# A change to a kernel

A Trainium2 kernel in raw Bass. Each change is traced through the code before it is run; then its result is given, and at the end why.

## The inputs

From the reference program:

~~~python
D_MODEL = 1024
BATCH = 1
SEQ = 256
DEPTH = 2
BRANCH_WIDTH = 512
N_BRANCHES = 3
HEAD_DIM = 64
NSA_HEADS = BRANCH_WIDTH // HEAD_DIM
NSA_KV_GROUPS = 2
NSA_GROUP = NSA_HEADS // NSA_KV_GROUPS
NSA_WIDTH = NSA_HEADS * HEAD_DIM
CMP_LEN = 32
CMP_STRIDE = 16
SLC_BLOCK = 64
SLC_TOPN = 16
WINDOW = 512
CMP_HIDDEN = 256
Q_BLOCK = 128
CONV_WIDTH = BRANCH_WIDTH
CONV_K = 3
RET_HEADS = 4
RET_HEAD_DIM = BRANCH_WIDTH // RET_HEADS
RET_WIDTH = RET_HEADS * RET_HEAD_DIM
RET_CHUNK = 128
ROPE_BASE = 10000.0
D_FF = 3584
N_EXPERTS = 8
TOP_K = 2
N_DENSE = (DEPTH + 1) // 2
N_MOE = DEPTH // 2
LN_EPS = 1e-5
ALPHA = (2.0 * DEPTH) ** 0.25
BETA = (8.0 * DEPTH) ** -0.25
SPLIT_SIZES = (NSA_WIDTH, 6 * NSA_KV_GROUPS * HEAD_DIM, 3 * NSA_HEADS,
               CONV_WIDTH, CONV_WIDTH, CONV_WIDTH,
               RET_WIDTH, RET_WIDTH, RET_WIDTH, RET_WIDTH,
               N_BRANCHES * D_MODEL)
IN_COLS = sum(SPLIT_SIZES)
_drawn_inputs = setup_inputs
def setup_inputs(seed: int = 0) -> dict:
    key = jax.random.key(seed)
    ks = jax.random.split(key, 24)
    f32 = jnp.float32
    def nrm(k, shape, scale):
        return jax.random.normal(k, shape, f32) * scale
    L = DEPTH
    return {
        "x": nrm(ks[0], (BATCH, SEQ, D_MODEL), 1.0),
        "w_in": nrm(ks[1], (L, D_MODEL, IN_COLS), D_MODEL ** -0.5),
        "cmp_pos": nrm(ks[2], (L, 2, CMP_LEN, HEAD_DIM), 0.1),
        "cmp_w1": nrm(ks[3], (L, 2, CMP_LEN * HEAD_DIM, CMP_HIDDEN), (CMP_LEN * HEAD_DIM) ** -0.5),
        "cmp_b1": nrm(ks[4], (L, 2, CMP_HIDDEN), 0.01),
        "cmp_w2": nrm(ks[5], (L, 2, CMP_HIDDEN, HEAD_DIM), CMP_HIDDEN ** -0.5),
        "cmp_b2": nrm(ks[6], (L, 2, HEAD_DIM), 0.01),
        "conv_w": nrm(ks[7], (L, CONV_K, CONV_WIDTH), CONV_K ** -0.5),
        "ret_gn_g": 1.0 + nrm(ks[8], (L, RET_WIDTH), 0.01),
        "ret_gn_b": nrm(ks[9], (L, RET_WIDTH), 0.01),
        "w_br": nrm(ks[10], (L, N_BRANCHES, BRANCH_WIDTH, D_MODEL), BETA * BRANCH_WIDTH ** -0.5),
        "w_out": nrm(ks[11], (L, D_MODEL, D_MODEL), BETA * D_MODEL ** -0.5),
        "ln1_g": 1.0 + nrm(ks[12], (L, D_MODEL), 0.01),
        "ln1_b": nrm(ks[13], (L, D_MODEL), 0.01),
        "ln2_g": 1.0 + nrm(ks[14], (L, D_MODEL), 0.01),
        "ln2_b": nrm(ks[15], (L, D_MODEL), 0.01),
        "ffn_gate": nrm(ks[16], (N_DENSE, D_MODEL, D_FF), D_MODEL ** -0.5),
        "ffn_up": nrm(ks[17], (N_DENSE, D_MODEL, D_FF), D_MODEL ** -0.5),
        "ffn_down": nrm(ks[18], (N_DENSE, D_FF, D_MODEL), BETA * D_FF ** -0.5),
        "moe_router": nrm(ks[19], (N_MOE, D_MODEL, N_EXPERTS), D_MODEL ** -0.5),
        "moe_gate": nrm(ks[20], (N_MOE, N_EXPERTS, D_MODEL, D_FF), D_MODEL ** -0.5),
        "moe_up": nrm(ks[21], (N_MOE, N_EXPERTS, D_MODEL, D_FF), D_MODEL ** -0.5),
        "moe_down": nrm(ks[22], (N_MOE, N_EXPERTS, D_FF, D_MODEL), BETA * D_FF ** -0.5),
    }
def setup_inputs(seed=0):
    import zlib
    import numpy as np
    out = dict(_drawn_inputs(seed))
    spreads = {}
    factors = {'cmp_pos': 8.0,
     'cmp_b1': 41.564,
     'cmp_b2': 37.054,
     'ret_gn_g': 34.754,
     'ret_gn_b': 33.178,
     'ln1_g': 2.925,
     'ln2_g': 3.163,
     'ln2_b': 2.989,
     'ln1_b': 4.248}
    for name, (base, spread) in spreads.items():
        noise = np.random.default_rng([zlib.crc32(name.encode()), seed]).standard_normal(out[name].shape)
        drawn = base * np.exp(spread * noise) if base else spread * noise
        out[name] = __import__('jax').numpy.asarray(drawn.astype(out[name].dtype))
    for name, factor in factors.items():
        out[name] = (out[name] * factor).astype(out[name].dtype)
    return out
~~~

## The kernel

This version passes the check below. Parts that the changes do not touch are left out, as marked.

~~~python
from contextlib import ExitStack
import numpy as np
import concourse.bass as bass
from concourse import mybir
F32 = mybir.dt.float32
F32R = mybir.dt.float32r
BF16 = mybir.dt.bfloat16
I32 = mybir.dt.int32
U32 = mybir.dt.uint32
ALU = mybir.AluOpType
ACT = mybir.ActivationFunctionType
AX_X = mybir.AxisListType.X
P = 128
D = 1024
T = 256
TT = T // P
L = 2
DK = D // P
WB = 512
DH = 64
NH = WB // DH
NG = 2
NR = NH // NG
CL, CS = 32, 16
NC = T // CS - 1
# ... lines 26 to 37 left out
SUB = 2048
MIX = 46
FFN = 6 * NB
LAYER = MIX + FFN
MOE0 = LAYER + MIX
RING = 3
RAW = 6
NEXT = (0, MIX, LAYER, MOE0)
NSUBS = MOE0 + NE * FFN
PA = (0, 1)
SB = 2
TB = 4
YB = 6
MB = 7
ZS, ZN = 82, NG * NC + 1
NORM_BANKS = (0, 1, 6, 7)
SCATTER = (YB, MB, TB, TB + 1)
# ... lines 55 to 59 left out
STEPS = []
for _qt in range(TT):
    STEPS += [("full", _qt, 0, 0), ("cmp", _qt, None, None), ("full", _qt, 0, 1), ("full", _qt, 1, 0),
              ("full", _qt, 1, 1)]
NS = len(STEPS)
# ... lines 65 to 68 left out
GROUP_ENDS = [j for j, s in enumerate(STEPS) if s[0] == "full" and s[3] == 1]
BRANCH0 = 24
OUT0 = 42
# ... lines 72 to 78 stand in the diff
B_W = B_TOK + 2 * TT
S_POS, S_B1, S_W2K, S_W2V, S_B2K, S_CONV, S_GNG, S_GNB, S_B2V = 0, 256, 260, 516, 644, 645, 657, 661, 665
S_W = S_B2V + DH
# ... lines 82 to 88 stand in the diff
    def mark(self, ins):
        ins.then_inc(self.sem, 1)
        self.n = self.n + 1
    def wait(self):
        self.eng.wait_ge(self.sem, self.n)
    def link(self, ins):
        self.mark(ins)
        self.wait()
def trunk(nc, wstream, x, consts, constb, small, ln, router, out):
    with ExitStack() as ctx:
        def sb(name, shape, dt=F32):
            return ctx.enter_context(nc.sbuf_tensor(name, shape, dt))
        def sem(name):
            return ctx.enter_context(nc.semaphore(name))
        raw = sb("raw", [P, RAW, SUB])
        w_hi = sb("w_hi", [P, RING, SUB], F32R)
        w_lo = sb("w_lo", [P, RING, SUB], F32R)
# ... lines 106 to 111 left out
        merged = sb("merged", [P, DK, T])
        qT = sb("qT", [P, NH // 2, T])
        kT = sb("kT", [P, 2, NG, T])
# ... lines 115 to 121 stand in the diff
        bufC = sb("bufC", [P, 4, T])
        rv = sb("rv", [P, TT, WB])
        rg = sb("rg", [P, 4, T])
        G = sb("G", [P, 4, T])
# ... lines 126 to 137 stand in the diff
        sm = sb("sm", [P, L, S_W])
        stat = sb("stat", [P, 64])
        bst = sb("bst", [P, 8, 6])
# ... lines 141 to 152 left out
        PS = ctx.enter_context(nc.psum_tensor("PS", [P, 8, 512], F32))
        ident = cst[:, C_ID:C_ID + P]
# ... lines 155 to 164 left out
        before = cb[:, B_LT:B_LT + P]
# ... lines 166 to 191 left out
        logits = PS[:, SB + 1:TB + 2:2, 0:2 * NE]
        landed = [sem(f"landed{i}") for i in range(RAW)]
        half_done, hi_done, lo_done = sem("half_done"), sem("hi_done"), sem("lo_done")
        part_hi, part_rdy, warm_rdy = sem("part_hi"), sem("part_rdy"), sem("warm_rdy")
        sub_used = sem("sub_used")
        half_unit = sem("half_unit")
        act_free, dve_free = sem("act_free"), sem("dve_free")
        const_in, lnp_in, wr_in, out_dma = (sem(n) for n in ("const_in", "lnp_in", "wr_in", "out_dma"))
# ... lines 200 to 206 stand in the diff
            sem(n) for n in ("hid_rdy", "ht_ps", "hbias_rdy", "hidT_rdy", "w2_ps", "kc_rdy"))
        s_ps, max_rdy, exp_rdy, prob_rdy, pt_ps, ptA_rdy, ptD_rdy, av_ps, yA_hi, yA_lo = (
            sem(n) for n in ("s_ps", "max_rdy", "exp_rdy", "prob_rdy", "pt_ps", "ptA_rdy", "ptD_rdy", "av_ps",
                             "yA_hi", "yA_lo"))
        yB_hi, yB_lo = sem("yB_hi"), sem("yB_lo")
        rs_ps, inn_rdy, ra_ps, gvar_rdy, gstd_rdy, on_rdy, rt_ps, tanh_rdy, yC_rdy, yC_hi, yC_lo = (
            sem(n) for n in ("rs_ps", "inn_rdy", "ra_ps", "gvar_rdy", "gstd_rdy", "on_rdy",
# ... lines 214 to 220 stand in the diff
            sem(n) for n in ("wr_hi_rdy", "wr_rdy", "log_ps", "cnt_in", "cnt_ps", "table_rdy", "wts_rdy", "pool_chain"))
        router_exp, router_exped = sem("router_exp"), sem("router_exped")
        pick_rdy, back_rdy, gather_ps, xe_hi_rdy, xe_rdy, bt_ps, bt_rdy = (
            sem(n) for n in ("pick_rdy", "back_rdy", "gather_ps", "xe_hi_rdy", "xe_rdy", "bt_ps", "bt_rdy"))
        rows_ps, rows_rdy, rows_out, rows_in = (sem(n) for n in ("rows_ps", "rows_rdy", "rows_out", "rows_in"))
        esilu_rdy, ehid_rdy, et_ps, ehT_hi, ehT_rdy, y_hi_rdy, y_rdy, scat_ps, acc_rdy = (
            sem(n) for n in ("esilu_rdy", "ehid_rdy", "et_ps", "ehT_hi", "ehT_rdy", "y_hi_rdy", "y_rdy", "scat_ps", "acc_rdy"))
        act_chain, dve_chain = sem("act_chain"), sem("dve_chain")
        block = ctx.enter_context(nc.Block())
        @block.sync
        def _(sp):
# ... lines 232 to 240 stand in the diff
                    sp.dma_start(sm[:, 0, 0:S_B1], small[0][:, 0:S_B1]).then_inc(pos_in, 16)
                if t == 3:
                    sp.dma_start(cst[:, P:C_W], consts[:, P:C_W]).then_inc(const_in, 16)
                    sp.dma_start(cstf, constb).then_inc(const_in, 16)
                    sp.dma_start(sm[:, 0, S_B1:S_W], small[0][:, S_B1:S_W]).then_inc(const_in, 16)
                    sp.dma_start(sm[:, 1, :], small[1]).then_inc(const_in, 16)
            rest = NSUBS - RAW
            def load(slot, src, index):
                sp.wait_ge(lo_done, index - RAW + 1)
                sp.dma_start(raw[:, slot], src).then_inc(landed[slot], 16)
            with sp.Fori(0, rest // RAW) as i:
# ... lines 252 to 256 left out
            sp.wait_ge(table_rdy, 2)
# ... lines 258 to 269 left out
        def _(pe):
# ... lines 271 to 317 left out
            def tm_block(outs, slot, lhs, ks, cols, first, final, at=0):
                for bank, tok, c0 in outs:
                    o = PS[:, bank, :]
                    for n, k in enumerate(ks):
                        lh, ll = lhs(k, tok)
                        w0 = (at + n) * cols + c0
                        wh, wl = w_hi[:, slot, w0:w0 + 512], w_lo[:, slot, w0:w0 + 512]
                        mm(o, lh, wh, start=(first and n == 0), stop=False)
                        mm(o, lh, wl, start=False, stop=False)
                        last = mm(o, ll, wh, start=False, stop=(final and n == len(ks) - 1))
                return last
            def last_pair(s, lhs, outs, ks, cols, b=None):
                for t in range(TT):
                    if t == 1 and b is not None:
                        for o in outs[2:]:
                            for n in range(2):
                                last = tm_block([o], (s + n) % RING, lhs, ks[n], cols, False, n == 1)
                                if o is outs[3]:
                                    last.then_inc(sub_used, 1)
                            if o is outs[2]:
                                last.then_inc(half_ps, 1)
                        break
                    for n in range(2):
                        if t == 0:
# ... lines 342 to 349 stand in the diff
                        last.then_inc(tok_ps, 1)
            def stay_busy(n):
                for _ in range(n):
                    mm(PS[:, SB, :], identb, cb[:, 0:512], start=True, stop=True)
            def to_features(n):
                for t in range(TT):
                    if n == 0:
                        if t == 0:
                            pe.wait_ge(id_in, 16)
                        else:
                            stay_busy(2)
# ... lines 361 to 373 left out
            def mixer(l):
# ... lines 375 to 380 left out
                def first_part(k):
                    if k % 2 == 0:
                        pe.wait_ge(part_rdy, k // 2 + 1)
                def proj(s, u):
                    if s == 0:
                        if l:
                            sub_ready(base)
                        first_unit(2 * l, PA[0], base % RING, None if l else first_part).then_inc(sub_used, 1)
# ... lines 389 to 391 left out
                    if u in TOKEN_UNITS:
                        tm_unit(PA[u % 2], (base + s) % RING, lambda: attention_between(s)).then_inc(sub_used, 1)
                        return
                    fm_unit(PA[u % 2], (base + s) % RING, (0,) if u == 5 else (0, 1), xT_hi, xT_lo, DK, 2 * P,
                            lambda: attention_between(s)).then_inc(sub_used, 1)
                def compress(s):
# ... lines 398 to 408 left out
                    last.then_inc(sub_used, 1)
                def gates_to_tokens():
                    pe.wait_ge(act_free, unit_count(NU - 1, "act") * l + unit_count(5, "act"))
                    for t in range(TT):
                        last = nc.tensor.transpose(PS[:, TB, t * 24:(t + 1) * 24], ngT[:, t * P:(t + 1) * P],
                                                   ident[0:24, 0:24])
                    last.then_inc(vt_ps, 1)
                def hidden_to_features():
                    pe.wait_ge(const_in, 16 * 4)
                    pe.wait_ge(hid_rdy, l + 1)
                    for n in range(4):
                        last = mm(PS[:, MB, n * ZN:(n + 1) * ZN], hid[0:ZS, n * P:(n + 1) * P], fold,
                                  start=True, stop=True)
                    last.then_inc(ht_ps, 1)
                def compressed_kv():
                    pe.wait_ge(hidT_rdy, l + 1)
                    for c in range(2):
# ... lines 426 to 438 stand in the diff
                def scores(j):
                    kind, qt, g, a = STEPS[j]
                    n = NS * l + j
# ... lines 442 to 444 left out
                    if kind == "cmp":
                        pe.wait_ge(kc_rdy, l + 1)
                        m = cmpb[:, qt, :].unsqueeze(1).broadcast_to([P, NH // 2, NC])
                        o = [PS[:, SB + par, 0:8 * NH].rearrange("p (i n) -> p i n", n=16)[:, :, 0:NC]
                             for par in range(2)]
                        for par in range(2):
# ... lines 451 to 456 left out
                    else:
                        w = (qt + 1) * P
                        m = maskb[:, P:2 * P].unsqueeze(1).broadcast_to([P, 2, P])
                        o = [PS[:, SB + par, :].rearrange("p (i k) -> p i k", i=2) for par in range(2)]
                        for par in range(2):
                            mm(o[par][:, :, qt * P:w], identb, m, start=True, stop=False, skip_group_check=True)
                        for i in range(2):
                            for par in range(2):
                                last = mm(o[par][:, i, 0:w], query(NR * g + 2 * i + par, qt),
                                          kT[par * DH:(par + 1) * DH, a, g, 0:w], start=False, stop=(i == 1),
                                          skip_group_check=True)
                    last.then_inc(s_ps, 1)
                def transposes(j):
# ... lines 470 to 478 stand in the diff
                                last = nc.tensor.transpose(PS[:, TB + kb, r * P:(r + 1) * P],
                                                           prob[:, r, kb * P:(kb + 1) * P], ident)
                    last.then_inc(pt_ps, 1)
                def weighted(j):
                    kind, qt, g, a = STEPS[j]
                    n = NS * l + j + 1
                    pe.wait_ge(ptA_rdy, n)
                    pe.wait_ge(ptD_rdy, second_banks(NS - 1) * l + second_banks(j))
                    if kind == "cmp":
                        return
                    if a == 0:
                        pe.wait_ge(yA_lo, len(GROUP_ENDS) * l + sum(e < j for e in GROUP_ENDS))
                    o = [PS[par * DH:(par + 1) * DH, YB, 0:2 * P] for par in range(2)]
                    for kb in range(qt + 1):
                        for par in range(2):
                            last = mm(o[par], V[:, a, kb, g * DH:(g + 1) * DH],
# ... lines 495 to 504 stand in the diff
                    if h >= 2:
                        pe.wait_ge(inn_rdy, RH * l + h - 1)
                    elif h == 0:
# ... lines 508 to 510 left out
                def ret_sums(h):
# ... lines 512 to 514 left out
                    b, cols = h % 2, slice(h * P, (h + 1) * P)
                    mm(PS[:, TB, cols], inn[:, b, 0:P], rv[:, 0, cols], start=True, stop=True)
# ... lines 517 to 527 left out
                def branch(s, b):
# ... lines 529 to 534 left out
                    for n in range(2):
# ... lines 536 to 540 left out
                        last.then_inc(half_unit if n == 0 else sub_used, 1)
                def project_out(s):
                    def lhs(k, t):
                        c = (k + 4) % DK
                        return act_hi[:, c, t * P:(t + 1) * P], act_lo[:, c, t * P:(t + 1) * P]
                    if s < OUT0 + 2:
# ... lines 547 to 549 left out
                        tm_block([(SB, 0, 0), (TB, 1, 0)], (base + s) % RING, lhs,
                                 range(4 * kh, 4 * kh + 4), 512, kh == 0, kh == 1).then_inc(sub_used, 1)
# ... lines 552 to 596 left out
            def dense():
                f0 = MIX
                def up(b, s, which, first=False):
                    banks = (0, 1) if which == "gate" else (6, 7)
                    for n in range(2):
                        sub_ready(s + n)
                        if first and which == "gate" and n == 0:
                            first_unit(1, banks[0], static[0] % RING).then_inc(sub_used, 1)
# ... lines 605 to 607 left out
                        fm_unit(banks[n], (static[0] + n) % RING, (0, 1), xT_hi, xT_lo, DK,
                                2 * P).then_inc(sub_used, 1)
                    static[0] += 2
                def down(b, s, first=False, final=False):
                    def lhs(k, t):
                        return act_hi[:, k, t * P:(t + 1) * P], act_lo[:, k, t * P:(t + 1) * P]
                    outs = [(SB + 2 * t + c, t, 512 * c) for t in range(TT) for c in range(2)]
# ... lines 615 to 617 left out
                    for n in range(2):
                        sub_ready(s + n)
                        pe.wait_ge(hT_rdy, 2 * b + n + 1)
                        tm_block(outs, (static[0] + n) % RING, lhs, (2 * n, 2 * n + 1), 1024, first and n == 0,
                                 False).then_inc(sub_used, 1)
# ... lines 623 to 642 left out
            def router_logits():
                router_high(1)
                for t in range(TT):
                    for k in range(DK):
                        if k % 4 == 0:
                            pe.wait_ge(xT_rdy, TT * 2 * 3 + 2 * t + k // 4 + 1)
# ... lines 649 to 655 stand in the diff
                mm(PS[:, 0, NE:2 * NE], before, m[1], start=True, stop=False)
# ... lines 657 to 663 stand in the diff
                for k in range(4 * half, 4 * half + 4):
                    for t in range(TT):
                        last = mm(PS[:, TB + k // 4, (k % 4) * P:(k % 4 + 1) * P], X[:, t, k * P:(k + 1) * P],
# ... lines 667 to 681 left out
            def experts():
# ... lines 683 to 692 left out
                def up_half(s, at, bank, n):
                    sub_ready(s)
                    tm_block([(bank, 0, 0)], at % RING, lhs_x, range(4 * n, 4 * n + 4), 512, n == 0,
                             n == 1).then_inc(sub_used, 1)
# ... lines 697 to 701 left out
                def down(n, s, at, first, final, lhs=lhs_h, ahead=False):
                    pe.wait_ge(ehT_rdy, n + 1)
                    for h in range(2):
# ... lines 705 to 707 left out
                        tm_block([(SB + c, 0, 512 * c) for c in range(2)], (at + h) % RING, lhs,
                                 (2 * h, 2 * h + 1), 1024, first and h == 0, final and h == 1).then_inc(sub_used, 1)
# ... lines 710 to 728 left out
                def scatter(i):
                    pe.wait_ge(bt_rdy, i + 1)
                    for n in range(4):
# ... lines 732 to 734 left out
                        o, to, of = PS[:, SCATTER[n], :], backT[:, t * P:(t + 1) * P], slice(c * 512, (c + 1) * 512)
                        mm(o, to, y_hi[:, of], start=True, stop=False)
                        mm(o, to, y_lo[:, of], start=False, stop=True).then_inc(scat_ps, 1)
# ... lines 738 to 766 left out
        def _(act):
            activate = nc.scalar.activation
            chain = Chain(act, act_chain)
            def split(at, k=0):
                act.wait_ge(landed[at % RAW], (k + (at // RAW + 1)) * 16)
                if at >= RING:
                    act.wait_ge(sub_used, k * 6 + (at - RING + 1))
                src = raw[:, at % RAW]
                activate(w_hi[:, at % RING, 0:SUB // 2], src[:, 0:SUB // 2], ACT.Copy).then_inc(half_done, 1)
                activate(w_hi[:, at % RING, SUB // 2:SUB], src[:, SUB // 2:SUB], ACT.Copy).then_inc(hi_done, 1)
# ... lines 777 to 783 stand in the diff
                if n == 3:
                    act.wait_ge(wr_in, 16)
                    activate(wr2[:, :, 0:NE], wr, ACT.Copy).then_inc(wr_hi_rdy, 1)
                for t in range(TT if n else 0):
                    act.wait_ge(var_rdy, TT * (n - 1) + t + 1)
                    activate(rstd[:, t:t + 1], mv[:, t, 1:2], ACT.Sqrt, bias=eps[:, :]).then_inc(std_rdy, 1)
                    if n < 3 or (n == 3 and t == 0):
                        split(NEXT[n] - 2 + t + RING)
# ... lines 792 to 796 left out
            def high(n, b):
                act.wait_ge(norm_ps, 4 * n + b + 1)
                t, c = divmod(b, 2)
                activate(xT_hi[:, 4 * c:4 * c + 4, t * P:(t + 1) * P],
                         PS[:, NORM_BANKS[b], :].rearrange("p (k t) -> p k t", k=4), ACT.Copy).then_inc(xT_hi_rdy, 1)
            def load_norm(n):
                act.dma_start(lnp[:, :, :], ln[n - 1].partition_broadcast(P)).then_inc(lnp_in, 16)
            def mixer(l):
# ... lines 805 to 807 left out
                def after(s):
# ... lines 809 to 811 left out
                    act.wait_ge(hi_done, base + s + RING)
# ... lines 813 to 822 left out
                    act.wait_ge(sub_used, base + s + 1)
                    if s in (1, 3):
                        c = s - 1
                        activate(qT[:, c:c + 2], pa(HEAD[s]), ACT.Copy).then_inc(act_free, 1)
                    elif s == 0:
                        for g in range(NG):
                            for par in range(2):
                                activate(z[par * DH:(par + 1) * DH, 0, :, g].rearrange("p v r q -> p v q r"),
                                         pa(0)[g * DH:(g + 1) * DH, :, par::2].rearrange("p v (q r) -> p v q r", r=8),
                                         ACT.Copy).then_inc(z_hi_rdy, 1)
# ... lines 833 to 838 left out
                    elif s == 9:
                        activate(ngT[:, :], pa(5)[0:3 * NH, 0, :], ACT.Tanh, scale=0.5).then_inc(act_free, 1)
                    elif s == 8:
                        activate(hid[0:ZS, :], PS[0:ZS, YB, :], ACT.Copy).then_inc(hid_rdy, 1)
                    elif s in (10, 11):
                        c = 2 * (s - 10)
                        activate(bufA[:, c:c + 2], pa(s), ACT.Copy).then_inc(act_free, 1)
                    elif s == 15:
                        act.wait_ge(dve_free, unit_count(NU - 1, "dve") * l + unit_count(U_CONV_B + 1, "dve"))
                        activate(act_hi[:, 0:4], bufC[:, :, :], ACT.Copy).then_inc(yB_hi, 1)
                    elif s in (20, 21):
                        c = (s - 20) * T
                        activate(rv[:, :, c:c + T], pa(s), ACT.Copy).then_inc(act_free, 1)
                    elif s in (22, 23):
                        c = 2 * (s - 22)
                        activate(rg[:, c:c + 2], pa(s), ACT.Copy).then_inc(act_free, 1)
# ... lines 855 to 866 left out
                def merged_hi(half):
                    for n in range(2):
# ... lines 869 to 871 left out
                        activate(act_hi[:, s:s + 2], merged[:, c:c + 2], ACT.Copy, scale=0.5).then_inc(m_hi, 1)
                def exps(j):
                    kind, qt, g, a = STEPS[j]
                    act.wait_ge(max_rdy, NS * l + j + 1)
                    if kind == "cmp":
                        activate(cprob[:, :, :], cprob[:, :, :], ACT.Exp, scale=DH ** -0.5).then_inc(exp_rdy, 1)
# ... lines 878 to 880 left out
                    w = (qt + 1) * P
                    for r in range(NR):
                        last = activate(prob[:, r, 0:w], PS[:, SB + r // 2, (r % 2) * T:(r % 2) * T + w], ACT.Exp,
                                        bias=stat[:, 8 + r:9 + r], scale=DH ** -0.5, accum_out=stat[:, 16 + r:17 + r])
                    last.then_inc(exp_rdy, 1)
                def drain_transposes(j):
# ... lines 887 to 893 stand in the diff
                    kind, qt, g, a = STEPS[j]
                    act.wait_ge(av_ps, 8 * l + sum(s[0] == "full" for s in STEPS[:j + 1]))
                    activate(act_hi[:, 4 + 2 * g:6 + 2 * g, qt * P:(qt + 1) * P],
                             PS[:, YB, 0:2 * P].rearrange("p (c t) -> p c t", c=2), ACT.Copy).then_inc(yA_hi, 1)
# ... lines 898 to 905 stand in the diff
                    if s < MIX - 2:
                        split(base + s + RING)
                    if l == 1 and s == OUT0:
# ... lines 909 to 920 left out
                    if s == STEP0 - 1:
                        act.wait_ge(vt_ps, l + 1)
                        activate(gate[:, :, :].rearrange("p t c -> p (t c)"), PS[:, TB, 0:TT * 24], ACT.Copy,
                                 bias=0.5, scale=0.5).then_inc(v_rdy, 1)
                    if s == RET0:
                        load_norm(2 * l + 1)
                    if s == RET0 + 1:
# ... lines 928 to 930 left out
                        activate(rstd[:, 0:8], mv[:, 0:8, 1], ACT.Sqrt, bias=eps[:, :]).then_inc(gstd_rdy, 1)
                    if s == RET0 + 3:
                        act.wait_ge(yC_rdy, l + 1)
                        activate(act_hi[:, 0:4], bufC[:, :, :], ACT.Copy).then_inc(yC_hi, 1)
            def dense():
                f0 = MIX
                def silu_half(b, s, n, first=False):
                    act.wait_ge(sub_used, s + 1)
# ... lines 939 to 942 left out
                def hidden_half(b, n):
                    act.wait_ge(hid_ff, b * 2 + (n + 1))
                    activate(act_hi[:, 2 * n:2 * n + 2], hidden[:, 2 * n:2 * n + 2], ACT.Copy).then_inc(hT_hi_rdy, 1)
# ... lines 946 to 961 left out
            def experts():
                def gather(i):
                    for c in range(2):
                        act.wait_ge(gather_ps, i * 2 + (c + 1))
                        activate(xe_hi[:, 4 * c:4 * c + 4, :], PS[:, TB + c, :].rearrange("p (k t) -> p k t", k=4),
                                 ACT.Copy).then_inc(xe_hi_rdy, 1)
                def silu_block(n, s):
                    act.wait_ge(sub_used, s + 1)
                    activate(silu_e, PS[:, 0, :], ACT.Silu).then_inc(esilu_rdy, 1)
                def hidden_block(n):
                    act.wait_ge(et_ps, n + 1)
                    activate(hT_hi, PS[:, YB, :], ACT.Copy).then_inc(ehT_hi, 1)
                def hidden_last(n):
                    act.wait_ge(et_ps, n + 1)
                    activate(hL_hi, PS[:, YB, :].rearrange("p (k t) -> p k t", k=4), ACT.Copy).then_inc(ehT_hi, 1)
                def body(n, k, s, item=None, last=False):
                    for c in range(6):
                        if c == 5 and last:
                            hidden_last(n + 1)
                        if c == 2:
                            act.wait_ge(ehid_rdy, n + 1)
                            silu_block(n + 1, s + 1)
                            if item is not None:
                                act.wait_ge(bt_ps, item + 1)
                                activate(backT, PS[:, MB, 0:T], ACT.Copy).then_inc(bt_rdy, 1)
# ... lines 987 to 991 left out
                activate(backT, cst[:, 0:T], ACT.Copy, scale=0.0).then_inc(bt_rdy, 1)
                with act.Fori(0, n_items) as i:
# ... lines 994 to 1008 left out
                    act.wait_ge(sub_used, s0 + FFN)
                    for c in range(2):
                        activate(y_hi[:, c * 512:(c + 1) * 512], PS[:, SB + c, :], ACT.Copy).then_inc(y_hi_rdy, 1)
# ... lines 1012 to 1028 left out
            activate(acc, X[:, :, :], ACT.Copy, scale=ALPHA).then_inc(acc_rdy, 1)
            activate(y_hi, cst[:, 0:D], ACT.Copy, scale=0.0).then_inc(y_hi_rdy, 2)
            activate(y_lo, cst[:, 0:D], ACT.Copy, scale=0.0).then_inc(y_rdy, 2)
# ... lines 1032 to 1040 left out
        def _(pool):
# ... lines 1042 to 1085 left out
        def _(dve):
            v = nc.vector
            chain = Chain(dve, dve_chain)
            def split(at, k=0):
# ... lines 1090 to 1094 left out
                v.tensor_tensor(w_lo[:, at % RING, SUB // 2:SUB], src[:, SUB // 2:SUB],
                                w_hi[:, at % RING, SUB // 2:SUB], ALU.subtract).then_inc(lo_done, 1)
            def first_part(c):
                at = slice(c * SUB // 4, (c + 1) * SUB // 4)
                if c < 2:
                    dve.wait_ge(part_hi, c + 1)
                else:
                    dve.wait_ge(half_done if c == 2 else hi_done, 1)
                v.tensor_tensor(w_lo[:, 0, at], raw[:, 0, at], w_hi[:, 0, at], ALU.subtract).then_inc(part_rdy, 1)
# ... lines 1104 to 1106 left out
            def add_x(n, t, c):
                o = X[:, t, c * 512:(c + 1) * 512]
                return v.scalar_tensor_tensor(o, o, ALPHA, PS[:, SB + 2 * t + c, :], ALU.mult, ALU.add)
            def stats(n, t, c):
                src = X if n < 4 else acc
                return v.bn_stats(bst[:, 2 * t + c, :], src[:, t, c * 512:(c + 1) * 512])
# ... lines 1113 to 1126 stand in the diff
                        last = add_x(n, t, c)
                    chain.link(last)
                src = X if n < 4 else acc
                for c in halves:
                    last = stats(n, t, c)
                chain.link(last)
                halves = (0, 1)
                v.bn_aggr(mv[:, t, :], bst[:, 2 * t:2 * t + 2, :].rearrange("p a b -> p (a b)")).then_inc(var_rdy, 1)
                dve.wait_ge(std_rdy, TT * (n - 1) + t + 1)
                chain.link(v.reciprocal(rstd[:, t:t + 1], rstd[:, t:t + 1]))
                dve.wait_ge(lnp_in, 16 * n)
                cs = [slice(c * 512, (c + 1) * 512) for c in range(2)]
# ... lines 1139 to 1145 left out
            def norm(n):
# ... lines 1147 to 1151 left out
                if n < 4:
                    for b in range(4):
                        t, c = divmod(b, 2)
                        dve.wait_ge(xT_hi_rdy, 4 * n + b + 1)
# ... lines 1156 to 1163 stand in the diff
            def mixer(l):
                base = LAYER * l
                def pa(u):
                    return PS[:, PA[u % 2], :].rearrange("p (c t) -> p c t", c=2)
                def conv(k):
                    for c in range(4):
                        w = sm[:, l, S_CONV + 4 * k + c:S_CONV + 4 * k + c + 1]
# ... lines 1171 to 1198 left out
                def after(s, ms=(0, 1)):
                    if s >= OUT0:
                        if s == OUT0 + 1:
                            dve.wait_ge(sub_used, base + s + 1)
# ... lines 1203 to 1209 left out
                    dve.wait_ge(lo_done, base + s + RING - (ms == (0,)))
# ... lines 1211 to 1216 left out
                    if s in (0, 7, 12, 13, 14, 15, 16, 17, 18, 19):
                        dve.wait_ge(sub_used, base + s + 1)
# ... lines 1219 to 1251 left out
                    elif BRANCH0 <= s < OUT0:
# ... lines 1253 to 1256 left out
                        for m in ms:
# ... lines 1258 to 1260 left out
                            else:
                                dve.wait_ge(sub_used, base + s + 1)
# ... lines 1263 to 1271 left out
                def maxima(j):
                    kind, qt, g, a = STEPS[j]
# ... lines 1274 to 1288 left out
                def normalise(j):
                    kind, qt, g, a = STEPS[j]
# ... lines 1291 to 1294 left out
                    if kind == "cmp":
# ... lines 1296 to 1303 left out
                        v.tensor_tensor(cprob[:, :, :], cprob[:, :, :],
                                        stat[:, 40:40 + NH].unsqueeze(2).broadcast_to([P, NH, NC]),
                                        ALU.mult).then_inc(prob_rdy, 1)
                        return
                    w = (qt + 1) * P
                    chain.link(v.reciprocal(stat[:, 32:32 + NR], stat[:, 16:16 + NR]))
                    chain.link(v.tensor_tensor(stat[:, 40:40 + NR].rearrange("p (b i) -> p b i", b=2),
                                               stat[:, 32:32 + NR].rearrange("p (b i) -> p b i", b=2),
                                               gates[:, :, 2 * g:2 * g + 2, 1 + a], ALU.mult))
                    v.tensor_tensor(prob[:, :, 0:w], prob[:, :, 0:w],
                                    stat[:, 40:40 + NR].unsqueeze(2).broadcast_to([P, NR, w]),
# ... lines 1315 to 1327 stand in the diff
                    at = (slice(None), slice(4 + 2 * g, 6 + 2 * g), slice(qt * P, (qt + 1) * P))
                    v.tensor_tensor(act_lo[at], PS[:, YB, 0:2 * P].rearrange("p (c t) -> p c t", c=2), act_hi[at],
                                    ALU.subtract).then_inc(yA_lo, 1)
# ... lines 1331 to 1365 left out
                for s in range(MIX):
# ... lines 1367 to 1370 left out
                    if s == 9:
                        dve.wait_ge(ht_ps, l + 1)
                        o = PS[:, MB, 0:4 * ZN].rearrange("p (c n) -> p c n", c=4)
                        last = v.tensor_tensor(hbias[:, :], o[:, :, NG * NC], sm[:, l, S_B1:S_B1 + 4], ALU.add)
                        last.then_inc(hbias_rdy, 1)
                    if s == 10:
# ... lines 1377 to 1384 stand in the diff
                    if s == RET0 + 3:
                        retained()
                        after(s + 1, (0,))
                    if s < MIX - 2:
                        split(base + s + RING)
# ... lines 1390 to 1410 left out
            def dense():
                f0 = MIX
                def hidden_half(b, s, n):
                    dve.wait_ge(sub_used, s + 1)
# ... lines 1415 to 1497 left out
            def experts():
                n_items = dve.value_load(table[0:1, NX + 1:NX + 2], min_val=NE, max_val=NI)
                def hidden_block(n, s):
                    dve.wait_ge(sub_used, s + 1)
# ... lines 1502 to 1523 left out
                def add_scattered(i, ns):
                    for n in ns:
                        c, t = divmod(n, 2)
                        dve.wait_ge(scat_ps, i * 4 + (n + 1))
                        o = acc[:, t, c * 512:(c + 1) * 512]
                        if n == 0:
                            dve.wait_ge(acc_rdy, i * 4 + 1)
                        v.scalar_tensor_tensor(o, PS[:, SCATTER[n], :], wts[:, t, bass.ds(i, 1)], o, ALU.mult,
                                               ALU.add).then_inc(acc_rdy, 1)
                def lower_y(i):
                    for c in range(2):
                        dve.wait_ge(y_hi_rdy, i * 2 + (c + 1))
                        of = slice(c * 512, (c + 1) * 512)
                        v.tensor_tensor(y_lo[:, of], PS[:, SB + c, :], y_hi[:, of], ALU.subtract).then_inc(y_rdy, 1)
                with dve.Fori(0, n_items) as i:
                    s0 = i * FFN + MOE0
                    for t in range(TT):
                        last = v.tensor_scalar(back[:, t, :], iota, slots[:, t, bass.ds(i, 1)], None, ALU.is_equal)
                    last.then_inc(back_rdy, 1)
                    dve.wait_ge(gather_ps, i * 2 + 2)
                    picks(i + 1)
# ... lines 1545 to 1552 stand in the diff
                        body(i * NB + b, i * NB + b, s0 + b * 6 + 4)
                    k = i * NB + (NB - 2)
                    body(k, k, s0 + (FFN - 8), last=True)
# ... lines 1556 to 1560 left out
                    lower_y(i + 1)
                v.memset(stat[:, 0:1], 0.0).then_inc(rows_rdy, NX)
                add_scattered(n_items, range(4))
# ... lines 1564 to 1573 stand in the diff
            mixer(0)
            norm(1)
            dense()
# ... lines 1577 to 1637 left out
        for two in order:
# ... lines 1639 to 1661 left out
def constants():
# ... lines 1663 to 1668 left out
        at = C_DEC + 256 * h
# ... lines 1670 to 1675 left out
    c[:, C_IOTA:C_IOTA + P] = i
    c[:, C_IOTA8:C_IOTA8 + NE] = np.arange(NE)
    c[:, C_TRI8:C_TRI8 + NE * NE] = np.tril(np.ones((NE, NE)), -1).reshape(-1)
# ... lines 1679 to 1685 stand in the diff
    b = np.zeros((P, B_W), np.float32)
    b[:, B_ID:B_ID + P] = np.eye(P)
    b[:, B_MASK + P:B_MASK + 2 * P] = np.where(i[None, :] <= i[:, None], 0, NEG)
    b[:, B_CMP:B_CMP + TT * NC] = np.where(ok, 0, NEG).reshape(P, -1)
# ... lines 1690 to 1708 left out
~~~

## The check

Each version is built for the chip and then run in the instruction-level simulator with its race detector on. The run must end, and the outputs must be finite and agree with the reference within bounds. A version can fail by a data race, a semaphore race, a deadlock, NaN or inf, wrong values, a read of memory that it has not written, or a refusal by the build. The simulator fills memory that was never written with NaN and refuses most reads of bytes that still belong to an earlier tile. The race detector takes semaphore waits and drains, with what follows from them, as order. Queue order serves between TensorE's matmuls and transposes, except in the row-tile case below; on another engine it does not order a compute instruction's write after an earlier compute instruction's read, whatever the distance. It also counts as data races, when nothing orders them, two engines on one PSUM bank and 32-partition quadrant, reads included; two matmuls from different row tiles of one tiling mode into one bank and quadrant; and two Pool instructions in which different Q7 cores both read or both write the same 16 partitions, the cores being counted from each operand's start partition. A wait on an engine's compute instruction covers its earlier compute instructions. Most reads of SBUF or PSUM bytes last written under another tensor's name are refused, padding included.

## Change 1, to the kernel above

~~~diff
--- before.py
+++ after.py
@@ -72,7 +72,7 @@
 FIRST_BRANCH, MID_BRANCH, LAST_BRANCH = 0, 1, 2
 C_ID, C_DEC, C_COS, C_SIN, C_IOTA, C_IOTA8, C_TRI8, C_VALID = 0, 128, 1152, 1408, 1664, 1792, 1800, 1864
 C_ONES = C_VALID + TT * NC
-C_FOLD = C_ONES + NC
+C_FOLD = C_ONES + P
 C_W = C_FOLD + ZN
 B_ID, B_MASK, B_CMP, B_LT, B_ONE = 0, 128, 384, 384 + TT * NC, 512 + TT * NC
 B_TOK = B_ONE + 128
@@ -82,7 +82,7 @@
 def unit_count(u, who):
     return sum(w == who for w in UNITS[:u + 1])
 def second_banks(j):
-    return sum(k == "cmp" or qt == 1 for k, qt, _, _ in STEPS[:j + 1])
+    return sum(k == "full" and qt == 1 for k, qt, _, _ in STEPS[:j + 1])
 class Chain:
     def __init__(self, eng, sem):
         self.eng, self.sem, self.n = eng, sem, 0
@@ -115,7 +115,7 @@
         V = sb("V", [P, 2, TT, P])
         tmp = sb("tmp", [P, 2, T])
         hid = tmp[:, :, :].rearrange("p a t -> p (a t)")
-        hidT = sb("hidT", [P, 4, NG * NC])
+        hidT = sb("hidT", [P, 2, NG * NC])
         hbias = sb("hbias", [P, 4])
         bufA = sb("bufA", [P, 4, T])
         bufB = sb("bufB", [P, 4, T + 2])
@@ -126,12 +126,14 @@
         soft = sb("soft", [P, 2, D])
         prob, probT = soft[:, 0].rearrange("p (r k) -> p r k", r=NR), soft[:, 1]
         lnp = soft
-        cprobT = sb("cprobT", [16, NH * P])
-        cprob = sb("cprob", [P, NH, NC])
+        cprobT = sb("cprobT", [P, 2 * P])
+        cprobs = sb("cprobs", [P, NH, 32])
+        cprob = cprobs[:, :, 0:NC]
+        hidV = sb("hidV", [P, 2, NG, 4, 32])
         ngT = sb("ngT", [3 * NH, T])
         gate = sb("gate", [P, TT, 3 * NH])
         kcT = sb("kcT", [P, NG, NC])
-        Vc = sb("Vc", [NC, NG, DH])
+        Vc = sb("Vc", [P, 4, DH])
         cst = sb("cst", [P, C_W])
         cstf = rg[:, :, :].rearrange("p a t -> p (a t)")[:, 0:B_W]
         cb = sb("cb", [P, B_W], BF16)
@@ -200,7 +202,7 @@
         const_rdy = sem("const_rdy")
         id_in, pos_in = sem("id_in"), sem("pos_in")
         x_in = [sem(f"x_in{t}") for t in range(TT)]
-        part_in = [sem(f"part_in{c}") for c in range(3)]
+        part_in = sem("part_in")
         norm_rdy, norm_ps, xT_hi_rdy, xT_rdy = (sem(n) for n in ("norm_rdy", "norm_ps", "xT_hi_rdy", "xT_rdy"))
         z_hi_rdy, vt_ps, v_rdy = sem("z_hi_rdy"), sem("vt_ps"), sem("v_rdy")
         hid_rdy, ht_ps, hbias_rdy, hidT_rdy, w2_ps, kc_rdy = (
@@ -214,7 +216,7 @@
                              "rt_ps", "tanh_rdy", "yC_rdy", "yC_hi", "yC_lo"))
         rot_rdy = sem("rot_rdy")
         m_rdy, m_hi, m_lo = sem("m_rdy"), sem("m_hi"), sem("m_lo")
-        tok_ps, half_ps = sem("tok_ps"), sem("half_ps")
+        tok_ps, first_ps, half_ps = sem("tok_ps"), sem("first_ps"), sem("half_ps")
         var_rdy, std_rdy = sem("var_rdy"), sem("std_rdy")
         silu_rdy, hid_ff, hT_hi_rdy, hT_rdy = (sem(n) for n in ("silu_rdy", "hid_ff", "hT_hi_rdy", "hT_rdy"))
         wr_hi_rdy, wr_rdy, log_ps, cnt_in, cnt_ps, table_rdy, wts_rdy, pool_chain = (
@@ -232,9 +234,9 @@
             sp.dma_start(ident, consts[:, C_ID:C_ID + P]).then_inc(id_in, 16)
             for t in range(TT):
                 sp.dma_start(X[:, t, :], x[t * P:(t + 1) * P, :]).then_inc(x_in[t], 16)
-            for c in range(4):
-                at = slice(c * SUB // 4, (c + 1) * SUB // 4)
-                sp.dma_start(raw[:, 0, at], wstream[0][:, at]).then_inc(landed[0] if c == 3 else part_in[c], 16)
+            for c in range(2):
+                at = slice(c * SUB // 2, (c + 1) * SUB // 2)
+                sp.dma_start(raw[:, 0, at], wstream[0][:, at]).then_inc(landed[0] if c else part_in, 16)
             for t in range(1, RAW):
                 sp.dma_start(raw[:, t], wstream[t]).then_inc(landed[t], 16)
                 if t == 2:
@@ -342,8 +344,11 @@
                             sub_ready(s + n)
                             if b is not None:
                                 pe.wait_ge(hT_rdy, 2 * b + n + 1)
-                        last = tm_block([o for o in outs if o[1] == t], (s + n) % RING, lhs, ks[n], cols,
-                                        cols == 512 and n == 0, n == 1)
+                        own = [o for o in outs if o[1] == t]
+                        if t == 0 and n == 1 and b is not None:
+                            tm_block(own[:1], (s + n) % RING, lhs, ks[n], cols, False, True).then_inc(first_ps, 1)
+                            own = own[1:]
+                        last = tm_block(own, (s + n) % RING, lhs, ks[n], cols, cols == 512 and n == 0, n == 1)
                         if t == TT - 1:
                             last.then_inc(sub_used, 1)
                     if t == 0:
@@ -426,13 +431,13 @@
                         mm(PS[:, MB, 0:NG * NC], sm[:, l, S_W2K + c * P:S_W2K + (c + 1) * P], hidT[:, c, :],
                            start=(c == 0), stop=(c == 1))
                     for g in range(NG):
-                        o = PS[0:NC, MB, 64 + g * DH:64 + (g + 1) * DH]
+                        o = PS[:, MB, 64 + g * DH:64 + (g + 1) * DH]
                         for c in range(2):
-                            mm(o, hidT[:, 2 + c, g * NC:(g + 1) * NC], sm[:, l, S_W2V + c * DH:S_W2V + (c + 1) * DH],
+                            mm(o, hidV[:, c, g].rearrange("p a n -> p (a n)"), sm[:, l, S_W2V + c * DH:S_W2V + (c + 1) * DH],
                                start=(c == 0), stop=False)
                         last = mm(o, one_row, sm[0:1, l, S_B2V:S_B2V + DH], start=False, stop=True)
                     last.then_inc(w2_ps, 1)
-                one_row = cst[0:1, C_ONES:C_ONES + NC]
+                one_row = cst[0:1, C_ONES:C_ONES + P]
                 def query(h, qt):
                     b = (h % 2) * DH
                     return qT[b:b + DH, h // 2, qt * P:(qt + 1) * P]
@@ -470,9 +475,9 @@
                     kind, qt, g, a = STEPS[j]
                     pe.wait_ge(prob_rdy, NS * l + j + 1)
                     if kind == "cmp":
-                        for n in range(NH):
-                            last = mm(PS[0:NC, TB + n // 4, (n % 4) * P:(n % 4 + 1) * P], cprob[:, n, :], ident,
-                                      start=True, stop=True)
+                        for par in range(2):
+                            last = nc.tensor.transpose(PS[:, TB, par * P:(par + 1) * P], cprobs[:, 4 * par:4 * par + 4]
+                                                       .rearrange("p i n -> p (i n)"), ident)
                     else:
                         for kb in range(qt + 1):
                             for r in range(NR):
@@ -495,10 +500,11 @@
                                       probT[:, kb * 512 + par * 256:kb * 512 + (par + 1) * 256],
                                       start=(a == 0 and kb == 0), stop=False, skip_group_check=True)
                     if a == 1:
-                        for par in range(2):
-                            last = mm(o[par], Vc[:, g, :],
-                                      cprobT[0:NC, (4 * par + 2 * g) * P:(4 * par + 2 * g + 2) * P], start=False,
-                                      stop=True, skip_group_check=True)
+                        for e in range(2):
+                            for par in range(2):
+                                last = mm(o[par][:, e * P:(e + 1) * P], Vc[:, 2 * g + e, :],
+                                          cprobT[:, par * P:(par + 1) * P], start=False, stop=True,
+                                          skip_group_check=True)
                     last.then_inc(av_ps, 1)
                 def ret_scores(h):
                     bank = SB + h % 2
@@ -649,7 +655,7 @@
                         last = mm(logits[:, t, :], xT_lo[:, k, t * P:(t + 1) * P], wr2[:, k, :], start=False,
                                   stop=(k == DK - 1))
                 last.then_inc(log_ps, 1)
-                stay_busy(7)
+                stay_busy(4)
                 pe.wait_ge(cnt_in, 1)
                 m = [chosen_b[:, t, :] for t in range(TT)]
                 mm(PS[:, 0, 0:NE], before, m[0], start=True, stop=True)
@@ -657,7 +663,7 @@
                 mm(PS[:, 0, NE:2 * NE], ones, m[0], start=False, stop=True)
                 mm(PS[:, 0, 2 * NE:3 * NE], ones, m[0], start=True, stop=False)
                 mm(PS[:, 0, 2 * NE:3 * NE], ones, m[1], start=False, stop=True).then_inc(cnt_ps, 1)
-                stay_busy(4)
+                stay_busy(3)
             def gather_first(half):
                 if half == 0:
                     pe.wait_ge(pick_rdy, 1)
@@ -777,7 +783,8 @@
             def split_first():
                 for c in range(4):
                     at = slice(c * SUB // 4, (c + 1) * SUB // 4)
-                    act.wait_ge(landed[0] if c == 3 else part_in[c], 16)
+                    if c % 2 == 0:
+                        act.wait_ge(landed[0] if c else part_in, 16)
                     activate(w_hi[:, 0, at], raw[:, 0, at], ACT.Copy).then_inc(
                         (part_hi, part_hi, half_done, hi_done)[c], 1)
             def norm(n):
@@ -887,7 +894,7 @@
                     kind, qt, g, a = STEPS[j]
                     act.wait_ge(pt_ps, NS * l + j + 1)
                     if kind == "cmp":
-                        activate(cprobT[0:NC, 0:512], PS[0:NC, TB, :], ACT.Copy).then_inc(ptA_rdy, 1)
+                        activate(cprobT[:, :], PS[:, TB, 0:2 * P], ACT.Copy).then_inc(ptA_rdy, 1)
                     else:
                         activate(probT[:, 0:512], PS[:, TB, :], ACT.Copy).then_inc(ptA_rdy, 1)
                 def drain_group(j):
@@ -898,8 +905,13 @@
                 def after_hidden():
                     act.wait_ge(hbias_rdy, l + 1)
                     for n in range(4):
-                        last = activate(hidT[:, n, :], PS[:, MB, n * ZN:n * ZN + NG * NC], ACT.Gelu_apprx_tanh,
-                                        bias=hbias[:, n:n + 1])
+                        own = PS[:, MB, n * ZN:n * ZN + NG * NC]
+                        if n < 2:
+                            to = hidT[:, n, :]
+                        else:
+                            own = own.rearrange("p (g n) -> p g n", g=NG).unsqueeze(2).broadcast_to([P, NG, 4, NC])
+                            to = hidV[:, n - 2, :, :, 0:NC]
+                        last = activate(to, own, ACT.Gelu_apprx_tanh, bias=hbias[:, n:n + 1])
                     last.then_inc(hidT_rdy, 1)
                 for s in range(MIX):
                     after(s)
@@ -1113,14 +1125,13 @@
             def norm_tokens(n, t):
                 halves = (0, 1) if n % 2 == 0 else (1,)
                 if n < 4:
+                    if n == 2:
+                        dve.wait_ge(half_ps if t else first_ps, 1)
+                        chain.link(add_x(n, t, 0))
+                        stats(n, t, 0)
+                        halves = (1,)
                     if t == 0:
                         dve.wait_ge(tok_ps, n)
-                    elif n == 2:
-                        dve.wait_ge(half_ps, 1)
-                        chain.link(add_x(n, t, 0))
-                        stats(n, t, 0)
-                        dve.wait_ge(sub_used, NEXT[n])
-                        halves = (1,)
                     else:
                         dve.wait_ge(sub_used, NEXT[n])
                     for c in halves:
@@ -1156,8 +1167,9 @@
                         at = (slice(None), slice(4 * c, 4 * c + 4), slice(t * P, (t + 1) * P))
                         v.tensor_tensor(xT_lo[at], PS[:, NORM_BANKS[b], :].rearrange("p (k t) -> p k t", k=4),
                                         xT_hi[at], ALU.subtract).then_inc(xT_rdy, 1)
-                        if n == 0 and b >= 2:
-                            first_part(b - 2)
+                        if n == 0 and b == 2:
+                            for c in range(4):
+                                first_part(c)
                     if n:
                         for t in range(2 if n < 3 else 0):
                             split(NEXT[n] - 2 + t + RING)
@@ -1315,13 +1327,10 @@
                                     ALU.mult).then_inc(prob_rdy, 1)
                 def drain_transposes(j):
                     kind, qt, g, a = STEPS[j]
-                    if kind != "cmp" and qt == 0:
+                    if kind == "cmp" or qt == 0:
                         return
                     dve.wait_ge(pt_ps, NS * l + j + 1)
-                    if kind == "cmp":
-                        v.tensor_copy(cprobT[0:NC, 512:1024], PS[0:NC, TB + 1, :]).then_inc(ptD_rdy, 1)
-                    else:
-                        v.tensor_copy(probT[:, 512:1024], PS[:, TB + 1, :]).then_inc(ptD_rdy, 1)
+                    v.tensor_copy(probT[:, 512:1024], PS[:, TB + 1, :]).then_inc(ptD_rdy, 1)
                 def drain_group(j):
                     kind, qt, g, a = STEPS[j]
                     dve.wait_ge(yA_hi, len(GROUP_ENDS) * l + GROUP_ENDS.index(j) + 1)
@@ -1377,8 +1386,10 @@
                         dve.wait_ge(w2_ps, l + 1)
                         v.tensor_scalar(kcT[:, :, :].rearrange("p g n -> p (g n)"), PS[:, MB, 0:NG * NC],
                                         sm[:, l, S_B2K:S_B2K + 1], None, ALU.add)
-                        v.tensor_copy(Vc[:, :, :].rearrange("p g c -> p (g c)"),
-                                      PS[0:NC, MB, 64:64 + NG * DH]).then_inc(kc_rdy, 1)
+                        for n in range(4):
+                            own = slice(32 * n, 32 * n + NC)
+                            last = v.tensor_copy(Vc[own, n, :], PS[own, MB, 64 + n // 2 * DH:64 + (n // 2 + 1) * DH])
+                        last.then_inc(kc_rdy, 1)
                     j, late = divmod(s + 1 - STEP0, 2)
                     if 0 <= j < NS and not late:
                         maxima(j)
@@ -1545,8 +1556,8 @@
                     split(MOE0 + 2, i * NB)
                     split(MOE0 + 3, i * NB)
                     split(MOE0 + 4, i * NB)
+                    add_scattered(i, (0, 1))
                     split(MOE0 + 5, i * NB)
-                    add_scattered(i, (0, 1))
                     hidden_block(i * NB, s0 + 3)
                     body(i * NB, i * NB, s0 + 4, i)
                     with dve.Fori(1, NB - 2) as b:
@@ -1564,10 +1575,11 @@
                 dve.wait_ge(acc_rdy, n_items * 4 + 5)
             v.memset(cb[:, 0:512], 0.0).then_inc(warm_rdy, 1)
             v.memset(bufB[:, :, 0:2], 0.0)
+            v.memset(cprobs[:, :, :], 0.0)
+            v.memset(hidV[:, :, :, :, :], 0.0)
+            v.memset(Vc[:, :, :], 0.0)
             v.memset(eps[:, :], EPS).then_inc(const_rdy, 1)
             norm(0)
-            first_part(2)
-            first_part(3)
             first_parts_done()
             split(1)
             split(2)
@@ -1679,7 +1691,7 @@
     q = np.arange(T).reshape(TT, P).T
     ok = q[:, :, None] >= (np.arange(NC) * CS + CL - 1)[None, None, :]
     c[:, C_VALID:C_VALID + TT * NC] = ok.reshape(P, -1)
-    c[:, C_ONES:C_ONES + NC] = 1
+    c[:, C_ONES:C_ONES + P] = 1
     for h in range(2):
         for j in range(ZN):
             c[48 * h + 16 * (j // NC) + j % NC, C_FOLD + j] = 1
~~~

### Trace

1. The diff, in order.
   - `C_FOLD` moves to `C_ONES + P`.
   - `second_banks` counts full steps with qt 1.
   - `hidT` shrinks to 2 chunks. `cprobT` becomes [128,256], `cprobs` [128,8,32] with `cprob` a view, `hidV` [128,2,2,4,32] is new, and `Vc` becomes [128,4,64].
   - `part_in` becomes one semaphore, for the first of two half DMAs. `first_ps` is new.
   - `last_pair` splits the t=0, n=1 block.
   - Compressed V, compressed transposes (bank 4) and weighted sums (bank 6) are rebuilt.
   - `stay_busy` counts drop.
   - `split_first`, the ACT drains, `after_hidden`, `norm_tokens`, `first_part` placement, the DVE drain and the `Vc` copies change.
   - `add_scattered(i, (0, 1))` moves before `split(MOE0 + 5)`.
   - Three memsets are added, and more ones go into the constants.

2. Constants and space. `one_row` reads 128 columns from `C_ONES`, and `c[:, C_ONES:C_ONES + P] = 1` fills exactly 128. `C_FOLD` begins after them, and the host fold loop uses the same name. Per-partition bytes: `cprobT` 4096 to 1024, `cprobs` 480 to 1024, `hidT` 480 to 240, `hidV` +2048, `Vc` 512 to 1024, `cst` +452. The net is +244 bytes; the total cannot be formed from the printed lines.

3. First weight tile. DMA c=0 increments `part_in`, and c=1 increments `landed[0]`. ACT waits `part_in` 16 at c=0, covering columns 0 to 1023 (quarters 0 and 1). It waits `landed[0]` 16 at c=2, covering quarters 2 and 3. Each semaphore has one DMA for that count, so its 16 cannot be met by another transfer's partial increments. That matches the Trainium skill's DMA page, which says only the full 16 means all data landed.

4. Does having all four `first_part` calls at b=2 make a cycle? DVE now waits `part_hi` 1 and 2, `half_done` 1 and `hi_done` 1 before lowering b=3. ACT's producers in `split_first` wait only on DMAs. If ACT first runs `high(0, 3)`, it needs `norm_ps` 4, which comes from PE transposes of X, not from DVE's b=3 lowering. PE's first unit waits for `part_rdy` and for features, but no DVE wait in this stretch names its result. The exact ACT order is left out; no printed wait closes a cycle.

5. `last_pair` with b set. In `dense`, `outs` is banks 2,3 (t=0), then 4,5 (t=1). At t=0, n=0 both banks are accumulated. At n=1, bank 2 finishes and increments `first_ps` to 1, then bank 3 finishes and `tok_ps` reaches 2. The arithmetic per bank is unchanged.
   - DVE at t=0 waits `first_ps` 1, adds bank 2, links, and takes stats into `bst[0]`. It then waits `tok_ps` 2 and adds half 1 only.
   - Is half 0 added twice? `halves = (1,)` precedes the loop, so no.
   - At t=1 it waits `half_ps`, adds bank 4, then falls to the `else` with `sub_used`.
   - While DVE reads bank 2, PE writes bank 3, then 4 and 5. There is no shared bank.
   - The unlinked `stats(n, t, 0)` is covered by the later linked stats before `bn_aggr`.

6. Compressed V. ACT writes `hidT` for n=0,1 and `hidV[:, n-2, :, :, 0:15]` for n=2,3. Input and output are both [128,2,4,15], the input with step 0 over the four copies. Pad columns 15 to 31 are zero from the DVE memset. Is that memset ordered before ACT's write and PE's read? ACT waits `hbias_rdy`, from a later DVE instruction, and PE waits `hidT_rdy` after that. Ordered.
   - `hidV[:, c, g]` flattens to 128 contiguous stationary columns. The output is all 128 partitions of bank 7, columns 64+64g. The start of each group clears bits over the bank, but the earlier group is complete and keeps its data, as the skill's PSUM page states.
   - Rows 32a to 32a+14 hold group g's V for a=0..3. DVE copies rows 32n to 32n+14 of group n//2 into `Vc[own, n]`: n=0,1 take g=0 and n=2,3 take g=1. Starts 0, 32, 64, 96 stay within one quadrant each, and only the last copy carries `kc_rdy`, the earlier ones being covered.

7. Compressed transposes. For par=0, `cprobs[:, 0:4]` gives a contiguous [128,128], landing in bank 4 columns 0 to 127; par=1 uses 128 to 255. Row 32i+n is index i, block n. Pads come from the memset, and printed writers of `cprob` touch only 0:15, so the transposed pads are zero rather than NaN. ACT copies all 256 columns into `cprobT`.
   - Weighted: `Vc[:, 2g+e]` is nonzero only in rows 32(2g+e) onward, selecting i=2g+e. The output goes to `o[par][:, e*P:(e+1)*P]`. The old slice was (4par+2g)P over two heads; for par=1, g=1 that meant indices 6 and 7, now i=2 and 3 of par 1. Same heads, same columns.
   - All `Vc` rows multiplying other blocks are memset zeros, ordered by `kc_rdy`.

8. Semaphore counts for the drain. DVE increments `ptD_rdy` only for full steps at qt 1: j=5, 7, 8, 9, four per layer. `second_banks(4)` is 0, `second_banks(5)` is 1, `second_banks(6)` stays 1, `second_banks(9)` is 4. These agree, and layer 1 adds 4.

9. The removed DVE wait on `pt_ps` for compressed steps: what else did it guard? The next DVE write of `cprob` is at j=6, after scores(6), which PE issues behind transposes(1). A wait on PE's score completion covers the earlier transposes. The `maxima` wait itself is left out, but the step must read scores of j=6. DVE no longer touches `cprobT`, so ACT alone writes it. At j=6 ACT waits `pt_ps` 7, issued behind weighted(4), the last reader.

10. Bank 4 on all quadrants. Earlier compressed products used only quadrant 0, so does the wider output meet a reader? The full step before it drains bank 4 through ACT, and PE's `weighted` waits `ptA_rdy` for that step. After transposes(1), `weighted` for the compressed step waits `ptA_rdy` before returning.

11. Fewer `stay_busy` matmuls write bank 2 only; `logits` sits in banks 3 and 5, and `pe.wait_ge(cnt_in, 1)` still guards the count. Nothing ordered by them is printed.

12. The moved `add_scattered(i, (0, 1))` waits `scat_ps` 4i+1 and 4i+2 before DVE lowers sub s0+5. Could PE want sub s0+5 before scattering? `body` begins with s0+4, and the next gate uses s0+4 and s0+5. Both versions already drain these scatters before `hidden_block(i * NB, s0 + 3)`, which needs only subs s0 to s0+3. A cycle needs PE to place the s0+5 use ahead of the scatter; that placement is left out, and printed `scatter` itself waits `bt_rdy`, not weights.

13. Weighing: head mapping, zero padding, counts and bank order all close. The riskiest new access is the full 128-row read of `cprobs` and `Vc` pads, closed by `v.memset(cprobs[:, :, :], 0.0)` and `v.memset(Vc[:, :, :], 0.0)` before their semaphores. The residual risk is the unseen expert ordering and the 244 bytes. The forecast is a pass.

Verdict before the run: it passes the check (chance of passing: 83 in 100).

### Result

The version passed the check.

## Why change 1 passed

A near version failed with a data race:

~~~text
PsumBankConflict: PSUM bank conflict (core 0): PE WRITE(PS) and the earlier PE WRITE(PS) both use PSUM bank 6, partitions 0-31, and nothing orders them: the earlier instruction is PE instruction #732 and engine PE is only synchronized with PE instructions through #675. PSUM collision: two Tensor Engine matmuls from different row tiles (stationary operands at SBUF partitions 0 and 32, tiling mode 32x64) write the same PSUM bank quadrant (partitions 0-63 and 0-63) without ordering. The PE array runs different row tiles of one tiling mode concurrently; on trn2 this is NRT error 1004 (PSUM_COLLISION) at 4 or more fp32 columns per matmul and silently wrong sums at 1-2 columns.
[cut]
~~~

From that version to this one:

~~~diff
--- before.py
+++ after.py
@@ -134,5 +134,5 @@
         gate = sb("gate", [P, TT, 3 * NH])
         kcT = sb("kcT", [P, NG, NC])
-        Vc = sb("Vc", [P, NG, DH])
+        Vc = sb("Vc", [P, 4, DH])
         cst = sb("cst", [P, C_W])
         cstf = rg[:, :, :].rearrange("p a t -> p (a t)")[:, 0:B_W]
@@ -502,8 +502,7 @@
                     if a == 1:
                         for e in range(2):
-                            own = slice(64 * g + 32 * e, 64 * g + 32 * e + NC)
                             for par in range(2):
-                                last = mm(o[par][:, e * P:(e + 1) * P], Vc[own, g, :],
-                                          cprobT[own, par * P:(par + 1) * P], start=False, stop=True,
+                                last = mm(o[par][:, e * P:(e + 1) * P], Vc[:, 2 * g + e, :],
+                                          cprobT[:, par * P:(par + 1) * P], start=False, stop=True,
                                           skip_group_check=True)
                     last.then_inc(av_ps, 1)
@@ -1388,6 +1387,8 @@
                         v.tensor_scalar(kcT[:, :, :].rearrange("p g n -> p (g n)"), PS[:, MB, 0:NG * NC],
                                         sm[:, l, S_B2K:S_B2K + 1], None, ALU.add)
-                        v.tensor_copy(Vc[:, :, :].rearrange("p g c -> p (g c)"),
-                                      PS[:, MB, 64:64 + NG * DH]).then_inc(kc_rdy, 1)
+                        for n in range(4):
+                            own = slice(32 * n, 32 * n + NC)
+                            last = v.tensor_copy(Vc[own, n, :], PS[own, MB, 64 + n // 2 * DH:64 + (n // 2 + 1) * DH])
+                        last.then_inc(kc_rdy, 1)
                     j, late = divmod(s + 1 - STEP0, 2)
                     if 0 <= j < NS and not late:
@@ -1577,4 +1578,5 @@
             v.memset(cprobs[:, :, :], 0.0)
             v.memset(hidV[:, :, :, :, :], 0.0)
+            v.memset(Vc[:, :, :], 0.0)
             v.memset(eps[:, :], EPS).then_inc(const_rdy, 1)
             norm(0)
~~~

The riskiest place is bank 6, where `weighted` adds the compressed product: `last = mm(o[par][:, e * P:(e + 1) * P], Vc[:, 2 * g + e, :],` with `cprobT[:, par * P:(par + 1) * P]`. For one `par`, both values of `e` write the same 64 partitions of that bank. Here every stationary operand starts at partition 0 and spans 128 rows, so both matmuls use one row tile and TensorE queue order is enough.

The near version sliced both operands with `own = slice(64 * g + 32 * e, 64 * g + 32 * e + NC)`. For g=0 that gives starts 0 and 32. Its message names stationary operands at 0 and 32, tiling mode 32x64, both on bank 6, partitions 0-63. With `par` 0 this is likely the e=0 and e=1 pair. The rule comes from the message and the Trainium skill's PSUM page: different row tiles of one tiling mode may not write one bank and quadrant unordered.

Reading all 128 rows is correct because `v.memset(Vc[:, :, :], 0.0)` zeroes each block and the copies fill only `Vc[own, n, :]`, rows 32n to 32n+14. The other heads' probabilities then meet zeros. The pass settles nothing about the chip.

The trace in hindsight. Steps 6 and 7 carried the values: the copies at 32n, the head mapping and the zero rows all recount correctly, as do the 244 bytes in step 2 and the `ptD_rdy` counts in step 8. But the risk the near run exposes was not tested: step 7 checks the full-height product for values, not row tiles, and step 13's "bank order all close" rests on no check of the two PE writes to bank 6. The outcome was reached without that reason.

Steps 4, 9 and 12 leaned on left-out ordering of ACT, of `weighted` against `transposes`, and of the expert scatter. The pass settles those doubts for the simulated run only.

To carry over. When a matmul contraction is cut into slices at partitions 0, 32, 64 or 96, check whether slices from different row tiles write one PSUM bank and quadrant. A full-height stationary operand with zeroed rows avoids that, if the zeros are written first and the moving operand's rows that meet them are written and finite too.
